# A change to a kernel

A Trainium2 kernel in Tile for eight cores. Each change is traced through the code before it is run; then its result is given, and at the end why.

## The inputs

From the reference program:

~~~python
D_MODEL = 1024
BATCH = 1
SEQ = 512
DEPTH = 1
DEC_BATCH = 1
DEC_SEQ = 1024
PAST_LEN = 128
HEAD_DIM = 64
HQ_A = 8
HKV_A = 2
H_B = 8
D_MIX = (HQ_A + H_B) * HEAD_DIM
SPLITS = (HQ_A * HEAD_DIM,
          HQ_A * HEAD_DIM + HKV_A * HEAD_DIM,
          HQ_A * HEAD_DIM + 2 * HKV_A * HEAD_DIM,
          HQ_A * HEAD_DIM + 2 * HKV_A * HEAD_DIM + H_B * HEAD_DIM,
          HQ_A * HEAD_DIM + 2 * HKV_A * HEAD_DIM + 2 * H_B * HEAD_DIM)
D_IN = HQ_A * HEAD_DIM + 2 * HKV_A * HEAD_DIM + 3 * H_B * HEAD_DIM
WINDOW = 128
BLK = 128
ROPE_THETA = 500000.0
ROT_DIM = HEAD_DIM // 4
GRID_W = 64
NA_ROWS = 8
NA_COLS = 16
NA_QROWS = 2
N_COLBLK = GRID_W // NA_COLS
KEY_COLS = 2 * NA_COLS
N_EXPERTS = 16
CAP_FACTOR = 2
D_EXPERT = 2 * D_MODEL
RMS_EPS = 1e-6
NEG_INF = -1e30
kernel_name = "hymba_window_natten_ec_moe_encoder"
_drawn_inputs = setup_float32
def setup_float32(seed: int = 0) -> dict:
    key = jax.random.key(0)
    ks = jax.random.split(key, 16)
    f32 = jnp.float32
    nrm = lambda k, shape, s: jax.random.normal(k, shape, f32) * s
    return {
        "x_prompt": nrm(ks[0], (BATCH, SEQ, D_MODEL), 1.0),
        "x_sample": nrm(ks[1], (DEC_BATCH, DEC_SEQ, D_MODEL), 1.0),
        "g_attn": 1.0 + nrm(ks[2], (DEPTH, D_MODEL), 0.01),
        "w_in": nrm(ks[3], (DEPTH, D_MODEL, D_IN), D_MODEL ** -0.5),
        "g_out_a": 1.0 + nrm(ks[4], (DEPTH, HQ_A * HEAD_DIM), 0.01),
        "g_out_b": 1.0 + nrm(ks[5], (DEPTH, H_B * HEAD_DIM), 0.01),
        "sink_a": nrm(ks[6], (DEPTH, HQ_A), 0.5),
        "rpb_b": nrm(ks[7], (DEPTH, H_B, 2 * NA_ROWS - 1, 2 * NA_COLS - 1), 0.1),
        "w_out": nrm(ks[8], (DEPTH, D_MIX, D_MODEL), D_MIX ** -0.5),
        "g_ffn": 1.0 + nrm(ks[9], (DEPTH, D_MODEL), 0.01),
        "w_router": nrm(ks[10], (DEPTH, D_MODEL, N_EXPERTS), D_MODEL ** -0.5),
        "w_gate": nrm(ks[11], (DEPTH, N_EXPERTS, D_MODEL, D_EXPERT), D_MODEL ** -0.5),
        "w_up": nrm(ks[12], (DEPTH, N_EXPERTS, D_MODEL, D_EXPERT), D_MODEL ** -0.5),
        "w_down": nrm(ks[13], (DEPTH, N_EXPERTS, D_EXPERT, D_MODEL), D_EXPERT ** -0.5),
        "g_final": 1.0 + nrm(ks[14], (D_MODEL,), 0.01),
    }
def setup_float32(seed=0):
    import zlib
    import numpy as np
    out = dict(_drawn_inputs(seed))
    spreads = {}
    factors = {'g_attn': 3.62,
     'g_out_a': 7.271,
     'g_out_b': 17.638,
     'sink_a': 64.0,
     'g_ffn': 6.211,
     'g_final': 32.886}
    for name, (base, spread) in spreads.items():
        noise = np.random.default_rng([zlib.crc32(name.encode()), seed]).standard_normal(out[name].shape)
        drawn = base * np.exp(spread * noise) if base else spread * noise
        out[name] = __import__('jax').numpy.asarray(drawn.astype(out[name].dtype))
    for name, factor in factors.items():
        out[name] = (out[name] * factor).astype(out[name].dtype)
    return out
def setup_inputs():
    return {k: jnp.asarray(v).astype(jnp.bfloat16) for k, v in setup_float32(0).items()}
~~~

## The kernel

This version passes the check below. Parts that the changes do not touch are left out, as marked.

~~~python
import numpy as np
import concourse.bass as bass
from concourse import mybir
BF = mybir.dt.bfloat16
FH = mybir.dt.float16
F32 = mybir.dt.float32
I32 = mybir.dt.int32
AF = mybir.ActivationFunctionType
ALU = mybir.AluOpType
AX = mybir.AxisListType
NEG = -1e30
EPS = 1e-6
CH = ("core_a", "core_b", "hbm")
GROUPS = [list(range(8))]
# ... lines 15 to 24 left out
def _consts():
# ... lines 26 to 41 left out
        for cc in range(64):
            J[g * 64 + 63 - cc, g * 64 + cc] = 1.0
    c["flip"] = J
    cm = np.zeros((128, 64))
# ... lines 46 to 49 left out
        cm[q] = NEG
        cm[q, cs:cs + 16] = 0.0
        rm[q, 8 if g == 0 else 0] = NEG
    c["colm"] = cm
    c["rowm"] = rm
    names, offs, parts, o = list(c), {}, [], 0
    for n in names:
        offs[n] = (o, c[n].shape[1])
        parts.append(c[n])
        o += c[n].shape[1]
    big = np.concatenate(parts, axis=1).astype(np.float32)
# ... lines 61 to 64 left out
    ib = np.concatenate([np.repeat(rs, 2, axis=1), rp], axis=1).astype(np.int32)
    tokid = np.broadcast_to(np.arange(1024)[None, :], (128, 1024)).astype(np.float32)
# ... lines 67 to 69 left out
    cs_, sn_ = np.cos(ang), np.sin(ang)
    cst = np.concatenate([np.concatenate([cs_, cs_], 0), np.concatenate([sn_, sn_], 0)], axis=1).astype(np.float32)
    return big, offs, fbig, ib, tokid, cst
def kernel(tc, ins, outs):
    nc = tc.nc
    big, offs, fbig, ibig, tokid_np, cst = _consts()
    d_big = nc.inline_tensor(big, name="cbig")
    d_f = nc.inline_tensor(fbig, name="cf")
    d_i = nc.inline_tensor(ibig, name="ci")
    d_t = nc.inline_tensor(tokid_np, name="ctok")
    d_cs = nc.inline_tensor(cst, name="ccs")
    pad = nc.dram_tensor("rpbpad", [1, 1024], BF)
    hd = {"p": nc.dram_tensor("hdp", [512, 1024], FH), "s": nc.dram_tensor("hds", [1024, 1024], FH)}
    SY, DA = mybir.DependencyClass.Sync, mybir.DependencyReason.DATA
    import contextlib
    es = contextlib.ExitStack()
    with es:
        cp = es.enter_context(tc.sbuf_pool(name="const", bufs=1))
# ... lines 88 to 93 stand in the diff
            return ps.tile([128, 512 if dt == F32 else 1024], dt, name=tag, tag=tag, bufs=2 if tag == "tb" else 1)
        def coll(out, in_, pattern, kind, stream=None):
            with tc.collective(replica_groups=GROUPS, shared_outs=[out], sems=1, stream=stream) as cc:
# ... lines 97 to 104 stand in the diff
        nc.scalar.preload_act_table_set("natural_log_exp_and_others")
        def pace(inst, mark):
# ... lines 107 to 114 stand in the diff
        iota, iota64 = CF[:, 128:129], CF[:, 129:130]
        ident_t = cp.tile([128, 128], BF, name="ident")
        identh = cp.tile([128, 128], FH, name="identh")
        nc.vector.tensor_copy(identh[:], identf)
        nc.vector.tensor_copy(ident_t[:], identf)
        ident = ident_t[:]
        ones = cp.tile([128, 128], BF, name="ones")
        nc.gpsimd.memset(ones[:], 1.0)
        gload = cp.tile([16, 128], BF, name="gload")
        nc.scalar.dma_start(out=gload[0:8, :], in_=ins["g_attn"][0].rearrange("(k p) -> k p", p=128))
        nc.scalar.dma_start(out=gload[8:16, 0:64], in_=ins["g_out_a"][0].rearrange("(k p) -> k p", p=64))
        nc.scalar.dma_start(out=gload[8:16, 64:128], in_=ins["g_out_b"][0].rearrange("(k p) -> k p", p=64))
        eps = cp.tile([128, 1], F32, name="eps")
        nc.vector.memset(eps[:], EPS)
# ... lines 129 to 153 stand in the diff
        nc.vector.tensor_copy(gT[:], gps[:, 0:16])
        def rstd_of(ssq, n, scale):
            ln = sp.tile([128, 1], F32, name="ln")
            r = sp.tile([128, 1], F32, name="rstd")
            ACT(out=ln[:n], in_=ssq, func=AF.Ln, bias=eps[:n], scale=scale)
            ACT(out=r[:n], in_=ln[:n], func=AF.Exp, scale=-0.5)
# ... lines 160 to 184 stand in the diff
            nc.sync.dma_start(out=T[g * 64:(g + 1) * 64], in_=src)
        sink = cp.tile([128, 1], BF, name="sink")
        nc.sync.dma_start(out=sink[:], in_=ins["sink_a"][0:1, 0:1].broadcast_to([128, 1]))
        CI = cp.tile([128, 24], I32, name="CI")
        gffn = cp.tile([128, 1024], BF, name="gffn")
# ... lines 190 to 196 stand in the diff
            if ch == 0:
                return xall["p"][:, k, :, :]
            return xall["s"][:, 4 * (ch - 1):4 * ch, k, :]
        qmarks = []
        def qkv(ch):
            o = ch * 512
            pq = pst("tb")
            for k in range(8):
                mm(pq[:], wi[:, k, 0:128], xrhs(ch, k), start=(k == 0), stop=(k == 7))
            ACT(out=qA[0:64, o:o + 512], in_=pq[0:64], func=AF.Copy, scale=0.125)
            TS(out=qB[64:128, o:o + 512], in0=pq[64:128], scalar1=0.125, scalar2=None, op0=ALU.mult)
            yield
            pk = pst("tb")
            for k in range(8):
# ... lines 211 to 218 stand in the diff
                mm(rp[:], cc_["rot"], dst[:, o:o + 512], start=True, stop=True)
                TT(out=t1[:, a], in0=rp[0:16], in1=CS[:, 1, o:o + 512], op=ALU.mult)
            yield
            TT(out=QK[0:16, :, o:o + 512], in0=t1[:], in1=t2[:], op=ALU.add)
            for half in range(2):
                pv = pst("tb")
                for i2 in range(2):
                    i = half * 2 + i2
                    for k in range(8):
                        if ch == 0:
                            l = xall["p"][:, k, 2 * i:2 * i + 2, :].rearrange("p a t -> p (a t)")
                        else:
                            l = xall["s"][:, 4 * (ch - 1) + i, k, :]
                        mm(pv[:, i2 * 128:(i2 + 1) * 128], l, wi[:, k, 256:384], start=(k == 0), stop=(k == 7))
                nc.vector.tensor_copy(vS[:, 4 * ch + 2 * half:4 * ch + 2 * half + 2, :], pv[:, 0:256].rearrange("p (a t) -> p a t", a=2))
                yield
        def drain(g):
            for _ in g:
                pass
# ... lines 238 to 246 stand in the diff
                         (gfin[:], ins["g_final"].rearrange("(a d) -> a d", a=1).broadcast_to([128, 1024])),
# ... lines 248 to 255 stand in the diff
                if mark is not None:
                    pace(i, mark)
        def load_gu(e, which, q, mark=None):
            t = wtile()
            w = ins["w_gate" if which == 0 else "w_up"][0, e, :, q * 512:(q + 1) * 512].rearrange("(k p) f -> p k f", p=128)
            wsplit(t, lambda h_: w[:, 4 * h_:4 * h_ + 4, :], 4, mark)
            return t
        def load_d(e, q, pool=None, mark=None):
            t = wtile(pool)
            w = ins["w_down"][0, e, q * 512:(q + 1) * 512, :].rearrange("(k p) d -> p k d", p=128)
            wsplit(t, lambda h_: w[:, 2 * h_:2 * h_ + 2, :], 2, mark)
            return t
        W = {}
# ... lines 269 to 280 stand in the diff
            nm, n, nb, tb, vb = ("p", idx, 4, 0, 0) if idx < 4 else ("s", idx - 4, 8, 512, 4)
            rows = nb * 2
            q0 = tb + n * 128
            lo, hi = max(0, n - 1), min(nb - 1, n + 1)
            NA = (hi - lo + 1) * 128
            r0 = 2 * n
            if rows > 8 and 4 <= r0 <= rows - 6:
                ks, nk, bias = r0 - 4, 9, Ti[:, :, :]
            else:
                ks = 0 if r0 < 4 or rows == 8 else rows - 8
                st = ks - r0 + 7
                nk, bias = 8, T[:, st:st + 8, :]
            k0 = tb + ks * 64
            d = nk - 8
            s_ = psc()
            if d:
                mm(s_[:, 448:512], qB[:, q0:q0 + 128], kT[:, k0:k0 + 64], start=True, stop=False)
                mm(s_[:, 448:512], cc_["flip"], bias[:, 0, :], start=False, stop=True)
            mm(s_[:, 0:NA], qA[:, q0:q0 + 128], kT[:, tb + lo * 128: tb + lo * 128 + NA], start=True, stop=False)
            if n > 0:
                mm(s_[:, 0:128], ident, cc_["mprev"], start=False, stop=False)
            if n < nb - 1:
                mm(s_[:, NA - 128:NA], ident, cc_["mnext"], start=False, stop=False)
            mm(s_[:, NA:NA + 1], ident, sink[:], start=False, stop=True)
            mm(s_[:, 512:1024], qB[:, q0:q0 + 128], kT[:, k0 + d * 64:k0 + d * 64 + 512], start=True, stop=False)
            mm(s_[:, 512:1024], cc_["flip"], bias[:, d:d + 8, :], start=False, stop=True)
            NB = nk * 64
            g = idx // 4
            if idx % 4 == 0:
                grp[g] = dict(den=sp.tile([128, 2, 4], F32, name="den"))
            den = grp[g]["den"]
            mA = sp.tile([128, 1], F32, name="mA", bufs=3)
            mB = sp.tile([128, 1], F32, name="mB", bufs=3)
            nc.vector.tensor_reduce(out=mA[:], in_=s_[:, 0:NA + 1], axis=AX.X, op=ALU.max, negate=True)
            nc.vector.tensor_reduce(out=mB[:], in_=s_[:, 1024 - NB:1024], axis=AX.X, op=ALU.max, negate=True)
            PA = sp.tile([128, 385], FH, name="PA", bufs=3)
            ACT(out=PA[:, 0:NA + 1], in_=s_[:, 0:NA + 1], func=AF.Exp, bias=mA[:], accum_out=den[:, 0, idx % 4:idx % 4 + 1])
            PB = PBs[idx % NPB]
            attn_marks.append(ACT(out=PB[:, 0:NB], in_=s_[:, 1024 - NB:1024], func=AF.Exp, bias=mB[:], accum_out=den[:, 1, idx % 4:idx % 4 + 1]))
            return dict(g=g, idx=idx, PA=PA, PB=PB, tA=NA // 128, tB=4 + d, lo=lo, ks=ks, vb=vb)
        def tail(b):
            tA, tB = b["tA"], b["tB"]
            pt_ = pst("ta", FH)
            for i in range(tA):
                nc.tensor.transpose(pt_[:, i * 128:(i + 1) * 128], b["PA"][:, i * 128:(i + 1) * 128], identh[:])
            PT = sp.tile([128, 1024], FH, name="PT", bufs=3)
            w = (tA + tB) * 128
            for i in range(tB):
                j = tA + i
                nc.tensor.transpose(pt_[:, j * 128:(j + 1) * 128], b["PB"][:, i * 128:(i + 1) * 128], identh[:])
            if b["idx"] % 2:
                nc.vector.tensor_copy(PT[:, 0:w], pt_[:, 0:w])
            else:
                ACT(out=PT[:, 0:w], in_=pt_[:, 0:w], func=AF.Copy)
            b["PT"] = PT
        def pv(b):
            tA, tB, PT, g = b["tA"], b["tB"], b["PT"], grp[b["g"]]
            i4 = b["idx"] % 4
            if i4 == 0:
                g["po"] = pst("po")
            po = g["po"]
            c0 = i4 * 128
            for i in range(tA):
                mm(po[:, c0:c0 + 64], PT[:, i * 128:(i + 1) * 128], vS[:, b["vb"] + b["lo"] + i, 0:64], start=(i == 0), stop=(i == tA - 1))
            for i in range(tB):
                j = tA + i
                mm(po[:, c0 + 64:c0 + 128], PT[:, j * 128:(j + 1) * 128], vS[:, b["vb"] + b["ks"] // 2 + i, 64:128], start=(i == 0), stop=(i == tB - 1))
            if i4 == 3:
                rd = sp.tile([128, 2, 4], F32, name="rd")
                nc.vector.reciprocal(rd[:], g["den"][:])
                ob = sp.tile([128, 4, 2, 64], FH, name="ob", bufs=1)
                TT(out=ob[:], in0=po[:].rearrange("p (n a d) -> p n a d", n=4, a=2),
                   in1=rd[:].rearrange("p a n -> p n a").unsqueeze(3).broadcast_to([128, 4, 2, 64]), op=ALU.mult)
                g["ob"] = ob
        def gfinish(gi):
            ob = grp[gi]["ob"]
            ot = pst("ta", FH)
            for i in range(4):
                nc.tensor.transpose(ot[:, i * 128:(i + 1) * 128], ob[:, i].rearrange("p a d -> p (a d)"), identh[:])
            dst = oT["p"][:].rearrange("p a t -> p (a t)") if gi == 0 else oT["s"][:, (gi - 1) * 4:gi * 4, :].rearrange("p a t -> p (a t)")
            ACT(out=dst, in_=ot[:, 0:512], func=AF.Copy)
        x2, hh, res = {}, {}, {}
        def post(nm):
# ... lines 364 to 374 stand in the diff
                mm(pn[:, 0:n], bones[:], sq[:, k, :], start=(k == 0), stop=(k == 7))
            lnt = sp.tile([128, 128], F32, name="lnt", bufs=1)
            rsb = sp.tile([128, 128], FH, name="rsb", bufs=1)
            ACT(out=lnt[:, 0:n], in_=pn[:, 0:n], func=AF.Ln, bias=eps[:], scale=1.0 / 512)
            ACT(out=rsb[:, 0:n], in_=lnt[:, 0:n], func=AF.Exp, scale=-0.5)
# ... lines 380 to 393 stand in the diff
            ssq = sp.tile([128, 1], F32, name="ssq")
            TT(out=ssq[:n], in0=ss2[:n, 0:1], in1=ss2[:n, 1:2], op=ALU.add)
            r = rstd_of(ssq[:n], n, 1.0 / 1024)
            h = cp.tile([n, 1024], FH, name="h" + nm)
            for c in range(2):
                cs_ = slice(c * 512, (c + 1) * 512)
                STT(out=h[:, cs_], in0=x2_[:, cs_], scalar=r[:n], in1=gffn[:n, cs_], op0=ALU.mult, op1=ALU.mult)
            x2[nm], hh[nm] = x2_, h
            yield
            hp = cp
            hT = sp.tile([128, 8, 128], FH, name="hT", bufs=1)
            for c in range(2):
                tp = pst("tb", FH)
# ... lines 407 to 409 left out
                if nm == "p":
# ... lines 411 to 416 left out
            yield
            pl = pst("tb")
            for k in range(8):
                mm(pl[:, 0:16], hT[:, k, :], wr[:, k, :], start=(k == 0), stop=(k == 7))
            lm = sp.tile([128, 1], F32, name="lm")
            nc.vector.tensor_reduce(out=lm[:], in_=pl[:, 0:16], axis=AX.X, op=ALU.max, negate=True)
            ex = sp.tile([128, 8, 2], F32, name="ex")
            sm = sp.tile([128, 1], F32, name="sm")
            ACT(out=ex[:].rearrange("p a b -> p (a b)"), in_=pl[:, 0:16], func=AF.Exp, bias=lm[:], accum_out=sm[:])
            rs_ = sp.tile([128, 1], F32, name="rs_")
            nc.vector.reciprocal(rs_[:], sm[:])
            ne = 1 if nm == "p" else 2
            af = cp.tile([128, 8, ne], F32, name="af" + nm)
            ao = cp.tile([128, 8, ne], F32, name="ao" + nm)
            if nm == "s":
                TS(out=af[:], in0=ex[:], scalar1=rs_[:], scalar2=None, op0=ALU.mult)
            else:
                for e in range(2):
                    pr = slice(e * 64, (e + 1) * 64)
                    TS(out=af[pr], in0=ex[pr, :, e:e + 1], scalar1=rs_[pr], scalar2=None, op0=ALU.mult)
            coll(ao[:], af[:], "R p S e -> S p R e", "rearrange", nm)
            coll(hd[nm][:], h[:], "R p f -> S (R p) f", "repeat", "h" + nm)
            yield
            yield
            key = cp.tile([128, 8, ne], F32, name="key" + nm)
            TS(out=key[:], in0=ao[:], scalar1=1e-30, scalar2=None, op0=ALU.max)
            kf = key[:].rearrange("p a b -> p (a b)").bitcast(I32)
            km = STT(out=kf, in0=kf, scalar=-1024, in1=CI[:, 16:24] if nm == "p" else CI[:, 0:16], op0=ALU.bitwise_and, op1=ALU.bitwise_or)
            if nm == "p":
                yield from rank_p(key)
# ... lines 447 to 459 stand in the diff
                    kk = c * 4 + k
                    nc.tensor.transpose(tp[:, k * 128:(k + 1) * 128], gx[:, kk * 128:(kk + 1) * 128], identh[:])
                src = tp[:, 0:512].rearrange("p (k t) -> p k t", k=4)
                if c == 0:
                    nc.vector.tensor_copy(xe[:, 0:4, :], src)
                else:
# ... lines 466 to 472 stand in the diff
                    pr = slice(q * 64, (q + 1) * 64)
                    nc.tensor.transpose(kr[pr, i * 64:(i + 1) * 64], key[pr, i, 0:1].broadcast_to([64, 64]), identf[pr, pr])
            ACT(out=krs, in_=kr[:], func=AF.Copy)
# ... lines 476 to 482 stand in the diff
                    yield
            sj = sp.tile([128, 512], FH, name="sj", bufs=1)
            ixf = sp.tile([128, 2], F32, name="ixf")
# ... lines 486 to 502 stand in the diff
                    for i in range(4):
                        nc.tensor.transpose(kr[:, i * 128:(i + 1) * 128], key[:, half * 4 + i, e:e + 1].broadcast_to([128, 128]), identf)
                    ACT(out=krs[e][:, half * 512:(half + 1) * 512], in_=kr[:], func=AF.Copy)
            rk = [psc(), psc()]
            sgn = []
            def count(e, i, g, last):
# ... lines 509 to 519 stand in the diff
            def index(e, sc0, sc1):
                sj = sp.tile([128, 512], FH, name="sj", bufs=1)
                ixf = sp.tile([128, 2], F32, name="ixf")
                for half, sc in ((0, sc0), (1, sc1)):
                    hs = slice(half * 512, (half + 1) * 512)
# ... lines 525 to 540 stand in the diff
                count(1, 4 + i, sgn[i], i == 3)
# ... lines 542 to 644 stand in the diff
                for f in range(16):
# ... lines 646 to 670 stand in the diff
        nc.vector.tensor_copy(yp[:, 0:512], tp[:, 0:512])
# ... lines 672 to 691 stand in the diff
                pd = pst("tb")
                pds.append(pd)
                for f in range(16):
                    c0 = (f % 4) * 1024 + q * 256
                    mm(pd[:, 0:256], hid[e][:, f, 64:192], W["d", e, f // 4][:, c0:c0 + 256], start=(f == 0), stop=(f == 15))
            qs = slice(q * 256, (q + 1) * 256)
            nc.vector.tensor_copy(ys[0][:, qs], pds[0][:, 0:256])
            ACT(out=ys[1][:, qs], in_=pds[1][:, 0:256], func=AF.Copy)
        def S(q):
            qs = slice(q * 256, (q + 1) * 256)
            Y = YQ[q % 2]
            for g in range(2):
                s_ = psc()
                for i4 in range(4):
                    i = g * 4 + i4
                    for e in range(2):
                        mm(s_[:, i4 * 256:(i4 + 1) * 256], res["Cs", e][:, i * 128:(i + 1) * 128], ys[e][:, qs], start=(e == 0), stop=(e == 1))
                nc.vector.tensor_copy(Y[:, g * 4:g * 4 + 2, :], s_[:, 0:512].rearrange("p (i d) -> p i d", i=2))
                ACT(out=Y[:, g * 4 + 2:g * 4 + 4, :], in_=s_[:, 512:1024].rearrange("p (i d) -> p i d", i=2), func=AF.Copy)
            coll(YI[q], Y[:], "R p S f -> S p R f", "rearrange", ("s", "hs")[q % 2])
        def R(q):
            qs = slice(q * 256, (q + 1) * 256)
            pz = pst("ta")
            for i in range(8):
                mm(pz[:, 0:256], ident, YI[q][:, i, :], start=(i == 0), stop=(i == 7))
            z = x2["s"][:, qs]
            TT(out=z, in0=pz[:, 0:256], in1=z, op=ALU.add)
            ACT(out=jk[:, qs], in_=z, func=AF.Square, accum_out=sss[:, q:q + 1])
        def Sp():
            for g in range(4):
                s_ = psc()
                for d2 in range(2):
                    d = g * 2 + d2
                    mm(s_[:, d2 * 512:(d2 + 1) * 512], yp[:, d * 128:(d + 1) * 128], res["Cp", 0][:], start=True, stop=True)
                nc.vector.tensor_copy(Yp[:, g * 2, :], s_[:, 0:512])
                ACT(out=Yp[:, g * 2 + 1, :], in_=s_[:, 512:1024], func=AF.Copy)
            coll(Ypi, Yp.rearrange("p k (s t) -> p k s t", s=8), "R p k S t -> S p R k t", "rearrange", "p")
        def Rp():
            ssp = sp.tile([128, 2], F32, name="ss2")
            z = x2["p"]
            for c in range(2):
# ... lines 733 to 736 left out
                cs_ = slice(c * 512, (c + 1) * 512)
# ... lines 738 to 759 left out
~~~

## The check

Each version is built for the chip and then run in the instruction-level simulator with its race detector on. The run must end, and the outputs must be finite and agree with the reference within bounds. A version can fail by a data race, a semaphore race, a deadlock, NaN or inf, wrong values, a read of memory that it has not written, or a refusal by the build. The simulator fills memory that was never written with NaN and refuses most reads of bytes that still belong to an earlier tile. Tile gives a tile its slot at its first write; tiles of one tag take their slots in the order in which the code first writes them, while other ready work may be reordered; a deadlock over slots is found when the kernel is built.

## Change 1, to the kernel above

~~~diff
--- before.py
+++ after.py
@@ -88,6 +88,9 @@
         wp = es.enter_context(tc.sbuf_pool(name="wring", bufs=8))
         ps = es.enter_context(tc.psum_pool(name="ps", bufs=1))
         sp = es.enter_context(tc.sbuf_pool(name="small", bufs=2))
+        bg = es.enter_context(tc.sbuf_pool(name="big", bufs=1))
+        def B(shape, dt, name, off, bufs=1):
+            return bg.tile(shape, dt, name=name, tag=name, offset=int(off * 1024), bufs=bufs)
         def psc(dt=F32):
             return ps.tile([128, 1024 if dt == F32 else 2048], dt, name="sc", tag="sc", bufs=2)
         def pst(tag, dt=F32):
@@ -97,8 +100,6 @@
                 (r,) = cc.sems
                 inc = cc.remote_dma_broadcast_einops(out, in_, remote_sem=r, **{kind: pattern})
                 cc.wait_inc(r, inc, acquire=[out])
-        ET = mybir.EngineType
-        es.enter_context(tc.manual_schedule(engines={ET.PE, ET.Activation, ET.DVE, ET.SP}))
         mm = nc.tensor.matmul
         TT, TS, STT = nc.vector.tensor_tensor, nc.vector.tensor_scalar, nc.vector.scalar_tensor_tensor
         ACT = nc.scalar.activation
@@ -107,8 +108,8 @@
             tc.add_manual_dep(inst.ins, mark.ins.name, mybir.DependencyInfo(SY, DA), reason="pace")
         xs = cp.tile([128, 1024], BF, name="xs")
         xp = cp.tile([64, 1024], BF, name="xp")
+        nc.sync.dma_start(out=xs[:], in_=ins["x_sample"][0])
         nc.sync.dma_start(out=xp[:], in_=ins["x_prompt"][0])
-        nc.sync.dma_start(out=xs[:], in_=ins["x_sample"][0])
         CF = cp.tile([128, 132], F32, name="CF")
         nc.scalar.dma_start(out=CF[:], in_=d_f[:])
         identf = CF[:, 0:128]
@@ -129,25 +130,23 @@
         zt = cp.tile([1, 1024], BF, name="zt")
         nc.vector.memset(zt[:], 0.0)
         nc.sync.dma_start(out=pad[:], in_=zt[:])
-        ees = contextlib.ExitStack()
-        early = ees.enter_context(tc.sbuf_pool(name="early", bufs=1))
         pid = nc.sync.partition_id()
         kvh = pid // 4
-        wi = early.tile([128, 8, 384], BF, name="wi")
+        wi = B([128, 8, 384], BF, "wi", 24)
         wsrc = ins["w_in"][0].rearrange("(k p) e -> p k e", p=128)
         for j, (base, idx) in enumerate([(0, pid), (768, pid), (512, kvh), (1280, pid), (640, kvh), (1792, pid)]):
             nc.sync.dma_start(out=wi[:, :, j * 64:(j + 1) * 64], in_=wsrc[:, :, bass.ds(idx * 64 + base, 64)])
         nc.sync.dma_start(out=pad[0:1, 128:128 + 465], in_=ins["rpb_b"][0, 0:1].rearrange("a r c -> a (r c)"))
-        C = early.tile([128, big.shape[1]], BF, name="C")
-        CS = early.tile([16, 2, 1536], BF, name="CS")
+        C = B([128, big.shape[1]], BF, "C", 72)
+        CS = B([16, 2, 1536], BF, "CS", 30)
         cc_ = {n: C[:, o:o + w] for n, (o, w) in offs.items()}
         bones = cp.tile([128, 128], BF, name="bones")
-        QK = early.tile([128, 2, 1536], FH, name="QK")
+        QK = B([128, 2, 1536], FH, "QK", 60)
         qA, kT = QK[:, 0, :], QK[:, 1, :]
-        qB = early.tile([128, 1536], FH, name="qB")
+        qB = B([128, 1536], FH, "qB", 66)
         nc.vector.memset(qA[64:128, :], 0.0)
         nc.vector.memset(qB[0:64, :], 0.0)
-        vS = early.tile([128, 12, 128], FH, name="vS")
+        vS = B([128, 12, 128], FH, "vS", 69)
         gps = pst("ta", BF)
         nc.tensor.transpose(gps[:, 0:16], gload[0:16, :], ident[0:16, 0:16])
         gT = cp.tile([128, 16], F32, name="gT")
@@ -160,25 +159,25 @@
             return r
         xall = {}
         tmark = None
-        for nm, xt, n in (("p", xp, 64), ("s", xs, 128)):
-            junk = early.tile([128, 1024], BF, name="junk", tag="junk")
+        for nm, xt, n in (("s", xs, 128), ("p", xp, 64)):
+            junk = B([128, 1024], BF, "junk", 90)
             ssq = sp.tile([128, 1], F32, name="ssq")
             ACT(out=junk[:n], in_=xt[:], func=AF.Square, accum_out=ssq[:n])
             r = rstd_of(ssq[:n], n, 1.0 / 1024)
-            xn = early.tile([128, 1024], FH, name="xn" + nm, tag="xm", bufs=2)
+            xn = B([128, 1024], FH, "xm", 86, 2)
             TS(out=xn[:n], in0=xt[:], scalar1=r[:n], scalar2=None, op0=ALU.mult)
             tp = pst("tb", FH)
             for k in range(8):
                 nc.tensor.transpose(tp[:, k * n:(k + 1) * n], xn[:n, k * 128:(k + 1) * 128], identh[:n, :n])
-            xT = early.tile([128, 8, n], FH, name="xT" + nm)
+            xT = B([128, 8, n], FH, "xT" + nm, 36 if nm == "s" else 38)
             tmark = TT(out=xT[:], in0=tp[:, 0:8 * n].rearrange("p (k t) -> p k t", k=8),
                        in1=gT[:, 0:8].unsqueeze(2).broadcast_to([128, 8, n]), op=ALU.mult)
-            xa = early.tile([128, 8, 8, n], FH, name="xa" + nm)
+            xa = B([128, 8, 8, n], FH, "xa" + nm, 0 if nm == "s" else 16)
             coll(xa[:], xT[:], "R p k t -> S p k R t" if nm == "p" else "R p k t -> S p R k t", "repeat", nm)
             xall[nm] = xa
         nc.gpsimd.dma_start(out=C[:], in_=d_big[:])
         nc.gpsimd.dma_start(out=CS[:], in_=d_cs[:].rearrange("p (a t) -> p a t", a=2))
-        T = early.tile([128, 16, 64], BF, name="T")
+        T = B([128, 16, 64], BF, "T", 74)
         pt = pad[:, :]
         for g in range(2):
             src = bass.AP(tensor=pt.tensor, offset=pt.offset + 128 - 31 * g - 48, ap=[[1, 64], [31, 16], [1, 64]])
@@ -190,7 +189,7 @@
         gfin = cp.tile([128, 1024], BF, name="gfin")
         wr = cp.tile([128, 8, 16], BF, name="wr")
         tokid = cp.tile([128, 1024], FH, name="tokid")
-        wo = early.tile([128, 8, 1024], BF, name="wo")
+        wo = B([128, 8, 1024], BF, "wo", 44)
         woh = wo[:].bitcast(FH)
         wos = ins["w_out"][0].rearrange("(a r p) d -> a p r d", a=2, p=64)
         def xrhs(ch, k):
@@ -211,8 +210,8 @@
                 mm(pk[:], wi[:, k, 128:256], xrhs(ch, k), start=(k == 0), stop=(k == 7))
             qmarks.append(ACT(out=kT[:, o:o + 512], in_=pk[:], func=AF.Copy))
             yield
-            t1 = sp.tile([16, 2, 512], FH, name="rt1", bufs=1)
-            t2 = sp.tile([16, 2, 512], FH, name="rt2", bufs=1)
+            t1 = B([16, 2, 512], FH, "rt1", 39)
+            t2 = B([16, 2, 512], FH, "rt2", 41)
             nc.gpsimd.tensor_tensor(out=t2[:], in0=QK[0:16, :, o:o + 512], in1=CS[:, 0, o:o + 512].unsqueeze(1).broadcast_to([16, 2, 512]), op=ALU.mult)
             for a, dst in ((0, qA), (1, kT)):
                 rp = pst("tb")
@@ -238,9 +237,8 @@
         def step(g, k=1):
             for _ in range(k):
                 next(g, None)
-        drain(qkv(0))
         TT(out=T[:], in0=T[:], in1=cc_["colm"].unsqueeze(1).broadcast_to([128, 16, 64]), op=ALU.add)
-        Ti = early.tile([128, 9, 64], BF, name="Ti")
+        Ti = B([128, 9, 64], BF, "Ti", 76)
         TT(out=Ti[:], in0=T[:, 3:12, :], in1=cc_["rowm"].unsqueeze(2).broadcast_to([128, 9, 64]), op=ALU.add)
         for dst, src in ((wo[0:64], wos[0]), (wo[64:128], wos[1]), (CI[:], d_i[:]),
                          (gffn[:], ins["g_ffn"][0:1, :].broadcast_to([128, 1024])),
@@ -248,8 +246,10 @@
                          (wr[:], ins["w_router"][0].rearrange("(k p) e -> p k e", p=128))):
             pace(nc.sync.dma_start(out=dst, in_=src), tmark)
         widx = [0]
-        def wtile(pool=None):
-            return (pool or wp).tile([128, 4096], BF, name="w", tag="w")
+        def wtile(d0=None):
+            if d0:
+                return B([128, 4096], BF, "wd0", 44, 4)
+            return wp.tile([128, 4096], BF, name="w", tag="w")
         def wsplit(out, src, kk, mark):
             for hh_ in range(2):
                 i = nc.sync.dma_start(out=out[:, hh_ * 2048:(hh_ + 1) * 2048], in_=src(hh_))
@@ -269,12 +269,12 @@
         NPB = 3
         PBs = []
         for i in range(NPB):
-            pb = early.tile([128, 640], FH, name=f"PB{i}")
+            pb = B([128, 640], FH, f"PB{i}", 78 + 1.25 * i)
             nc.gpsimd.memset(pb[:, 576:640], 0.0)
             PBs.append(pb)
-        pace(nc.gpsimd.dma_start(out=tokid[:], in_=d_t[:]), qmarks[0])
+        pace(nc.gpsimd.dma_start(out=tokid[:], in_=d_t[:]), tmark)
         nc.vector.tensor_copy(bones[:], cc_["bones"])
-        oT = {"p": early.tile([128, 8, 64], FH, name="oTp"), "s": early.tile([128, 8, 128], FH, name="oTs")}
+        oT = {"p": B([128, 8, 64], FH, "oTp", 84), "s": B([128, 8, 128], FH, "oTs", 82)}
         attn_marks = []
         grp = {}
         def scores(idx):
@@ -364,11 +364,11 @@
             n = 64 if nm == "p" else 128
             N = 8 * n
             xt = xp if nm == "p" else xs
-            mT = early.tile([128, 1024], FH, name="mT" + nm, tag="xm", bufs=2)[:, 0:8 * n].rearrange("p (k t) -> p k t", k=8)
+            mT = B([128, 1024], FH, "xm", 86, 2)[:, 0:8 * n].rearrange("p (k t) -> p k t", k=8)
             coll(mT, oT[nm][:], "R p S t -> S p R t", "rearrange", nm)
             yield
             yield
-            sq = early.tile([128, 1024], BF, name="sq" + nm, tag="junk")[:, 0:8 * n].rearrange("p (k t) -> p k t", k=8)
+            sq = B([128, 1024], BF, "junk", 90)[:, 0:8 * n].rearrange("p (k t) -> p k t", k=8)
             TT(out=sq, in0=mT, in1=mT, op=ALU.mult)
             pn = pst("tb")
             for k in range(8):
@@ -380,14 +380,14 @@
             TT(out=mT, in0=mT, in1=rsb[:, 0:n].unsqueeze(1).broadcast_to([128, 8, n]), op=ALU.mult)
             yield
             x2_ = cp.tile([n, 1024], F32, name="x2" + nm)
-            junk = early.tile([128, 1024], BF, name="junk", tag="junk")
+            junk = B([128, 1024], BF, "junk", 90)
             ss2 = sp.tile([128, 2], F32, name="ss2")
             for c in range(2):
                 py = pst("tb")
                 cs_ = slice(c * 512, (c + 1) * 512)
                 for k in range(8):
                     mm(py[:n], mT[:, k, :], woh[:, k, cs_], start=(k == 0), stop=(k == 7))
-                TT(out=x2_[:, cs_], in0=py[:n], in1=xt[:, cs_], op=ALU.add)
+                res["x2" + nm] = TT(out=x2_[:, cs_], in0=py[:n], in1=xt[:, cs_], op=ALU.add)
                 ACT(out=junk[:n, cs_], in_=x2_[:, cs_], func=AF.Square, accum_out=ss2[:n, c:c + 1])
                 if c == 0:
                     yield
@@ -447,13 +447,13 @@
             else:
                 res["keymark"] = km
                 yield from rank_s(key)
-        def gather(nm, e, ix, pool, **kw):
-            gx = pool.tile([128, 1024], FH, name="gx" + nm, **kw)
+        def gather(nm, e, ix):
+            gx = B([128, 1024], FH, "xm", 86, 2) if nm == "p" else B([128, 1024], FH, "gxs", 20, 2)
             nc.gpsimd.indirect_dma_start(out=gx[:], out_offset=None, in_=hd[nm][:],
                                          in_offset=bass.IndirectOffsetOnAxis(ap=ix[:, :1], axis=0))
             return gx
-        def xe_of(nm, e, gx, pool):
-            xe = pool.tile([128, 8, 128], FH, name="xe" + nm + str(e), bufs=1)
+        def xe_of(nm, e, gx):
+            xe = cp.tile([128, 8, 128], FH, name="xep") if nm == "p" else B([128, 8, 128], FH, f"xes{e}", 24 + 2 * e)
             for c in range(2):
                 tp = pst("tb", FH)
                 for k in range(4):
@@ -466,7 +466,7 @@
                     ACT(out=xe[:, 4:8, :], in_=src, func=AF.Copy)
             res["xe" + nm, e] = xe
         def rank_p(key):
-            krs = early.tile([128, 1024], BF, name="krsp", tag="junk")[:].bitcast(F32)
+            krs = B([128, 1024], BF, "junk", 90)[:].bitcast(F32)
             kr = pst("tb")
             for i in range(8):
                 for q in range(2):
@@ -476,7 +476,7 @@
             yield
             rk = pst("tb")
             for i in range(8):
-                G = early.tile([128, 512], BF, name="G", bufs=3)
+                G = B([128, 512], BF, "Gp", 76, 3)
                 TS(out=G[:], in0=krs, scalar1=key[:, i, 0:1], scalar2=None, op0=ALU.is_lt)
                 mm(rk[:], bones[:], G[:], start=(i == 0), stop=(i == 7))
                 if i % 3 == 2:
@@ -486,17 +486,16 @@
             STT(out=sj[:], in0=rk[:], scalar=iota64, in1=tokid[:, 0:512], op0=ALU.is_equal, op1=ALU.mult, accum_out=ixf[:, 0:1])
             ix = sp.tile([128, 1], I32, name="ix")
             nc.vector.tensor_copy(ix[:], ixf[:, 0:1])
-            gx = gather("p", 0, ix, early, tag="xm", bufs=2)
+            gx = gather("p", 0, ix)
             cm = cp.tile([128, 512], BF, name="Cp0")
             STT(out=cm[:], in0=rk[:], scalar=iota64, in1=krs, op0=ALU.is_equal, op1=ALU.mult)
             res["Cp", 0] = cm
             yield
             yield
-            xe_of("p", 0, gx, cp)
+            xe_of("p", 0, gx)
             yield
         def rank_s(key):
-            t2 = pools["t2"]
-            krs = [t2.tile([128, 1024], F32, name=f"krs{e}") for e in range(2)]
+            krs = [B([128, 1024], F32, f"krs{e}", 4 * e) for e in range(2)]
             for e in range(2):
                 for half in range(2):
                     kr = pst("tb")
@@ -509,11 +508,11 @@
                 for half in range(2):
                     mm(rk[e][:, half * 512:(half + 1) * 512], ones[:], g[:, half * 512:(half + 1) * 512], start=(i == 0), stop=last)
             for i in range(4, 8):
-                g = t2.tile([128, 1024], BF, name="Sg", bufs=4)
+                g = B([128, 1024], BF, "Sg", 8, 4)
                 ACT(out=g[:], in_=krs[1][:], func=AF.Sign, scale=-1.0, bias=key[:, i, 1:2])
                 sgn.append(g)
             for i in range(8):
-                g = t2.tile([128, 1024], BF, name="G", bufs=2)
+                g = B([128, 1024], BF, "Gs", 16, 2)
                 TS(out=g[:], in0=krs[0][:], scalar1=key[:, i, 0:1], scalar2=None, op0=ALU.is_lt)
                 count(0, i, g, i == 7)
             ixs = []
@@ -525,16 +524,16 @@
                     STT(out=sj[:], in0=rk[e][:, hs], scalar=sc, in1=tokid[:, hs], op0=ALU.is_equal, op1=ALU.mult, accum_out=ixf[:, half:half + 1])
                 ix = sp.tile([128, 1], I32, name="ix")
                 TT(out=ix[:], in0=ixf[:, 0:1], in1=ixf[:, 1:2], op=ALU.add)
-                return gather("s", e, ix, t2, bufs=2)
+                return gather("s", e, ix)
             def weigh(e, sc0, sc1):
-                cm = late.tile([128, 1024], BF, name=f"Cs{e}", bufs=1)
+                cm = B([128, 1024], BF, f"Cs{e}", 28 + 2 * e)
                 for half, sc in ((0, sc0), (1, sc1)):
                     hs = slice(half * 512, (half + 1) * 512)
                     STT(out=cm[:, hs], in0=rk[e][:, hs], scalar=sc, in1=krs[e][:, hs], op0=ALU.is_equal, op1=ALU.mult)
                 res["Cs", e] = cm
             gx0 = index(0, iota, iota)
             for i in range(4):
-                g = t2.tile([128, 1024], BF, name="G", bufs=2)
+                g = B([128, 1024], BF, "Gs", 16, 2)
                 TS(out=g[:], in0=krs[1][:], scalar1=key[:, i, 1:2], scalar2=2.0, op0=ALU.is_lt, op1=ALU.mult)
                 count(1, i, g, False)
             for i in range(4):
@@ -542,103 +541,58 @@
             gx1 = index(1, CF[:, 130:131], CF[:, 131:132])
             weigh(0, iota, iota)
             yield
-            xe_of("s", 0, gx0, late)
+            xe_of("s", 0, gx0)
             yield
             weigh(1, CF[:, 130:131], CF[:, 131:132])
-            xe_of("s", 1, gx1, late)
-        def gu_p0():
-            pg, pu = psc(), psc()
-            for q in range(4):
-                for a, pp in ((0, pg), (1, pu)):
-                    for f in range(4):
-                        for k in range(8):
-                            c0 = k * 512 + f * 128
-                            o0 = (q * 4 + f) * 64
-                            mm(pp[:, o0:o0 + 64], W[0, a, q][:, c0:c0 + 128], res["xep", 0][:, k, 0:64], start=(k == 0), stop=(k == 7))
-                    yield
-            res["gu0"] = (pg, pu)
-        def act_p0():
-            pg, pu = res["gu0"]
-            for half in range(2):
-                hs = slice(half * 512, (half + 1) * 512)
-                sg = late.tile([128, 512], F32, name="sg", bufs=2)
-                ACT(out=sg[:], in_=pg[:, hs], func=AF.Silu)
-                TT(out=hid[0][:, half * 8:half * 8 + 8, 0:64], in0=sg[:].rearrange("p (f t) -> p f t", f=8),
-                   in1=pu[:, hs].rearrange("p (f t) -> p f t", f=8), op=ALU.mult)
-        pools = {}
-        fill = qkv(1)
-        chain = None
-        blk = []
-        def close(i):
-            pv(blk[i])
-            if i % 4 == 3:
-                gfinish(blk[i]["g"])
-        for idx in range(12):
-            blk.append(scores(idx))
-            if idx in (1, 2):
-                for k in range(idx * 4 - 4, idx * 4):
-                    TS(out=woh[:, k, :], in0=wo[:, k, :], scalar1=gT[:, 8 + k:9 + k], scalar2=None, op0=ALU.mult)
-            if idx > 0:
-                tail(blk[idx - 1])
-            if idx == 4:
-                fill = qkv(2)
-            step(fill, 2 if idx < 4 else 3)
-            if idx > 1:
-                close(idx - 2)
-                if idx == 5:
-                    chain = post("p")
-            if idx == 3 or idx == 5:
-                drain(fill)
-            if chain is not None:
-                step(chain, 2 if idx > 5 else 1)
-            if idx < 8:
-                W[0, idx % 2, idx // 2] = load_gu(0, idx % 2, idx // 2, attn_marks[idx])
-        close(10)
-        tail(blk[11])
-        step(chain, 1)
-        close(11)
-        schain = post("s")
-        step(schain)
-        drain(chain)
-        f0 = gu_p0()
-        step(f0, 2)
-        step(schain, 2)
-        step(f0, 1)
-        step(schain, 2)
-        step(f0, 2)
-        step(schain)
-        step(f0)
-        ees.close()
-        late = es.enter_context(tc.sbuf_pool(name="late", bufs=4, reuse_waits="tile"))
-        tes = contextlib.ExitStack()
-        pools["t2"] = tes.enter_context(tc.sbuf_pool(name="tmp", bufs=1, reuse_waits="tile"))
-        step(schain)
-        hid = [late.tile([128, 16, 192], BF, name=f"hid{e}", bufs=1) for e in range(2)]
-        drain(f0)
-        act_p0()
-        step(schain, 2)
-        for q in range(4):
-            W["d", 0, q] = load_d(0, q, late, res["keymark"])
-        drain(schain)
-        tes.close()
-        late2 = es.enter_context(tc.sbuf_pool(name="late2", bufs=1, reuse_waits="tile"))
-        for q in range(4):
+            xe_of("s", 1, gx1)
+        def wscale():
+            for k in range(8):
+                TS(out=woh[:, k, :], in0=wo[:, k, :], scalar1=gT[:, 8 + k:9 + k], scalar2=None, op0=ALU.mult)
+        def attention(idx):
+            b = scores(idx)
+            tail(b)
+            pv(b)
+            if idx % 4 == 3:
+                gfinish(b["g"])
+        drain(qkv(1))
+        drain(qkv(2))
+        for idx in range(4, 12):
+            attention(idx)
+            W[0, idx % 2, (idx - 4) // 2] = load_gu(0, idx % 2, (idx - 4) // 2, attn_marks[-1])
+            if idx == 5:
+                wscale()
+        drain(post("s"))
+        drain(qkv(0))
+        for idx in range(4):
+            attention(idx)
+        drain(post("p"))
+        hid = [B([128, 16, 192], BF, f"hid{e}", 32 + 6 * e) for e in range(2)]
+        def silu_mul(s_, e, f0, nf, t0, nt):
+            w = nf * nt
+            sg = B([128, 512], F32, "sg", 94, 2)
+            ACT(out=sg[:, 0:w], in_=s_[:, 0:w], func=AF.Silu)
+            TT(out=hid[e][:, f0:f0 + nf, t0:t0 + nt], in0=sg[:, 0:w].rearrange("p (f t) -> p f t", f=nf),
+               in1=s_[:, 512:512 + w].rearrange("p (f t) -> p f t", f=nf), op=ALU.mult)
+        def gate_up(e, q, f0, nf, x, t0, nt):
             s_ = psc()
             for a in range(2):
-                for f in range(4):
+                for f in range(nf):
                     for k in range(8):
-                        c0 = k * 512 + f * 128
-                        o0 = a * 512 + f * 128
-                        mm(s_[:, o0:o0 + 128], W[0, a, q][:, c0:c0 + 128], res["xes", 0][:, k, :], start=(k == 0), stop=(k == 7))
-            sg = late.tile([128, 512], F32, name="sg", bufs=2)
-            ACT(out=sg[:], in_=s_[:, 0:512], func=AF.Silu)
-            TT(out=hid[0][:, q * 4:q * 4 + 4, 64:192], in0=sg[:].rearrange("p (f t) -> p f t", f=4),
-               in1=s_[:, 512:1024].rearrange("p (f t) -> p f t", f=4), op=ALU.mult)
+                        c0 = k * 512 + (f0 + f) * 128
+                        o0 = a * 512 + f * nt
+                        mm(s_[:, o0:o0 + nt], W[e, a, q][:, c0:c0 + 128], x[:, k, 0:nt], start=(k == 0), stop=(k == 7))
+            silu_mul(s_, e, q * 4 + f0, nf, t0, nt)
+        for q in range(4):
+            W["d", 0, q] = load_d(0, q, True, res["x2p"])
+        for q in range(4):
+            gate_up(0, q, 0, 4, res["xes", 0], 64, 128)
+        for q in range(4):
+            gate_up(0, q, 0, 4, res["xep", 0], 0, 64)
             W[1, 0, q], W[1, 1, q] = load_gu(1, 0, q), load_gu(1, 1, q)
-        x1 = late2.tile([128, 8, 192], FH, name="x1", bufs=1)
+        x1 = B([128, 8, 192], FH, "x1", 79)
         nc.gpsimd.tensor_copy(x1[:, :, 0:64], res["xep", 0][:, :, 64:128])
         nc.gpsimd.tensor_copy(x1[:, :, 64:192], res["xes", 1][:])
-        yT = late2.tile([128, 8, 128], BF, name="yT", bufs=1)
+        yT = B([128, 8, 128], BF, "yT", 82)
         def down_p(e):
             pd = pst("po")
             for d in range(8):
@@ -646,25 +600,14 @@
                     c0 = (f % 4) * 1024 + d * 128
                     mm(pd[:, d * 64:(d + 1) * 64], W["d", e, f // 4][:, c0:c0 + 128], hid[e][:, f, 0:64], start=(f == 0), stop=(f == 15))
             nc.vector.tensor_copy(yT[:, :, e * 64:(e + 1) * 64], pd[:].rearrange("p (d t) -> p d t", d=8))
+        down_p(0)
         for q in range(4):
             for fh in range(2):
-                s_ = psc()
-                for a in range(2):
-                    for f in range(2):
-                        for k in range(8):
-                            c0 = k * 512 + (fh * 2 + f) * 128
-                            o0 = a * 512 + f * 192
-                            mm(s_[:, o0:o0 + 192], W[1, a, q][:, c0:c0 + 128], x1[:, k, :], start=(k == 0), stop=(k == 7))
-                sg = late.tile([128, 512], F32, name="sg", bufs=2)
-                ACT(out=sg[:, 0:384], in_=s_[:, 0:384], func=AF.Silu)
-                f0_ = q * 4 + fh * 2
-                TT(out=hid[1][:, f0_:f0_ + 2, :].rearrange("p a t -> p (a t)"), in0=sg[:, 0:384], in1=s_[:, 512:896], op=ALU.mult)
+                gate_up(1, q, fh * 2, 2, x1, 0, 192)
             W["d", 1, q] = load_d(1, q)
-            if q == 0:
-                down_p(0)
         nc.scalar.preload_act_table_set("natural_log_exp_and_others")
         down_p(1)
-        yp = late2.tile([128, 1024], BF, name="yp", bufs=1)
+        yp = B([128, 1024], BF, "yp", 84)
         tp = pst("ta", BF)
         for d in range(8):
             nc.tensor.transpose(tp[:, d * 128:(d + 1) * 128], yT[:, d, :], ident)
@@ -672,20 +615,20 @@
         ACT(out=yp[:, 512:1024], in_=tp[:, 512:1024], func=AF.Copy)
         def fin(nm, z, ssq, n):
             r = rstd_of(ssq, n, 1.0 / 1024)
-            o = late2.tile([n, 1024], BF, name="o" + nm)
-            oall = late2.tile([128, 8, 1024], BF, name="oall" + nm, tag="oall", bufs=1)[0:n]
+            o = B([n, 1024], BF, "o" + nm, 92)
+            oall = B([128, 8, 1024], BF, "oall", 8)[0:n]
             dst = outs[0 if nm == "p" else 1][0].rearrange("(r p) f -> p r f", p=n)
             STT(out=o[:], in0=z, scalar=r[:n], in1=gfin[:n], op0=ALU.mult, op1=ALU.mult)
             coll(oall, o[:], "R p f -> S p R f", "repeat", nm)
             nc.sync.dma_start(out=dst, in_=oall)
-        ys = [late2.tile([128, 1024], BF, name=f"ys{e}", bufs=1) for e in range(2)]
-        YQ = [late2.tile([128, 8, 256], BF, name=f"YQ{q}", tag="YQ", bufs=2) for q in range(2)]
+        ys = [B([128, 1024], BF, f"ys{e}", 86 + 2 * e) for e in range(2)]
+        YQ = [B([128, 8, 256], BF, f"YQ{q}", 4 * q) for q in range(2)]
         Yp = wtile()[:].rearrange("p (k t) -> p k t", k=8)
         Ypi = wtile()[:].rearrange("p (r k t) -> p r k t", r=8, k=8)
         yi2 = [wtile() for _ in range(2)]
         YI = [yi2[q // 2][:, (q % 2) * 2048:(q % 2) * 2048 + 2048].rearrange("p (r f) -> p r f", r=8) for q in range(4)]
         sss = sp.tile([128, 4], F32, name="sss", bufs=1)
-        jk = late.tile([128, 512], F32, name="sg", bufs=2)[:].bitcast(BF)
+        jk = B([128, 1024], BF, "jk", 90)
         def D(q):
             pds = []
             for e in range(2):
~~~

### Trace

1. Hunks in order.
- A pool `big` and the helper `B(shape, dt, name, off, bufs)` put each tile at a fixed KiB offset per partition.
- `manual_schedule` for PE, Activation, DVE and SP goes.
- The loads of `xs` and `xp` swap; the `early` tiles (`wi`, `C`, `CS`, `QK`, `qB`, `vS`) get offsets.
- The norm loop handles "s" first; `xas` is at 0, `xap` at 16.
- `T`, `wo`, `rt1`, `rt2`, `Ti`, `PB`, `oT`, `xm` and `junk` get offsets; the early `drain(qkv(0))` goes.
- `wtile(True)` makes `wd0` at 44 with 4 slots; `tokid` is paced on `tmark`.
- `post` stores `res["x2"+nm]`. `gather`, `xe_of`, `rank_p` and `rank_s` use `B`.
- The driver becomes qkv(1), qkv(2), attention 4 to 11, post("s"), qkv(0), attention 0 to 3, post("p").
- The expert gate and up matmuls go through `gate_up`; the `late`, `tmp` and `late2` tiles get offsets.

2. First-phase map, in KiB: `xas` is 8·8·128·2 B = 16, so 0–16. `xap` is 8·8·64·2 B = 8, so 16–24. `wi` is 8·384·2 B = 6, so 24–30. `CS` is 30–36, `xTs` 36–38, `xTp` 38–39, `rt1` 39–41, `rt2` 41–43, `wo` 44–60, `QK` 60–66, `qB` 66–69, `vS` 69–72, `C` from 72, `T` 74–76, `Ti` 76–77.125, PB0 to PB2 78–81.75, `oTs` 82–84, `oTp` 84–85, `xm` 86–90, `junk` 90–92. No two of these overlap if `C` has at most 1024 columns; its full column list is partly left out.

3. Second-phase map: `krs` 0–8, `Sg` 8–16, `Gs` two slots 16–20, `gxs` two slots 20–24, `xes` 24–28, `Cs` 28–32, `hid` 32–44, `wd0` 44–76, `Gp` 76–79, `x1` 79–82, `yT` 82–84, `yp` 84–86, `ys` 86–90, `jk` 90–92, `o` 92–94, `sg` 94–98. These reuse first-phase bytes, so each first write needs the older tile to be finished with.

4. `krs` and `Sg` against `xas` (0–16): readers of `xall["s"]` are qkv(1) and qkv(2), both drained ahead of post("s"). Those bytes are free in code order.

5. `Gs` against `xap` (16–24): who reads `xap`, and when? `xrhs(ch, k)` returns `xall["p"][:, k, :, :]` only for ch == 0, and the V part reads `xall["p"]` also only for ch == 0. That is `drain(qkv(0))`, now written after `drain(post("s"))`. But post("s") runs `yield from rank_s(key)`, whose loop does `g = B([128, 1024], BF, "Gs", 16, 2)` and `TS(out=g[:], in0=krs[0][:], ...)`. So `Gs` slot 0 (16–18) is first written, in code order, while `xap` still has its reads to come. `gxs` (20–24) has the same conflict, and `xes0` (24–26) and `xes1` (26–28) lie on `wi`, whose first 128 columns qkv(0) also reads.

6. Can the order rescue it? With `manual_schedule` gone, Tile may bring qkv(0) forward if it is ready. Its inputs `xap`, `wi` and `CS` do not depend on rank_s. Its first instruction, though, writes `pq = pst("tb")`, and the "tb" tag has two slots filled in code order. Earlier in code order on that tag are post("s")'s `pn`, `py`, `tp`, `pl`, rank_s's four `kr`, then two `tp` for each of `xe_of("s", 0, gx0)` and `xe_of("s", 1, gx1)`. Thus `pq` of qkv(0) cannot take a slot until those four `tp` tiles have been first written.

7. Follow the first such `tp`. It is written by `nc.tensor.transpose(..., gx[:, ...], identh[:])`. `gx0` comes from `index(0, iota, iota)`, which gathers by `ix`; `ix` comes from the STT reading `rk[0]`. `rk[0]` needs `count(0, i, g, i == 7)` for i = 0 to 7. At i = 0, `g` is `Gs` slot 0, bytes 16–18. That slot needs `xap` released, and the release depends on every accessor of `xap`, the matmuls of qkv(0) included. Those need `pq`, a "tb" slot, which comes after `tp`. The circle closes: Gs → xap release → qkv(0) matmuls → pq → tp of xe_of → gx0 → rk[0] → Gs.

8. Is a second "tb" slot a way out? No: the limit is the order of first writes, and `tp` precedes `pq` whatever number of slots is free. At the middle trip i = 4, slot 0 would be reused again; at i = 7 the count would end. Neither trip is reached, because i = 0 has no slot.

9. Could the overlap across tags be ignored instead? Then `Gs` would overwrite `xap`, and qkv(0) would read another tile's bytes. The printed lines do not show how `offset=` is accounted for; slot accounting by release leads to the circle, and the other reading would end as a stale read.

10. Remaining places. `Gp` over `Ti` and `PB0`: rank_p runs inside post("p"), after all twelve attention blocks. `wd0` over `wo` to `T`: its loads are issued after post("p") and paced on `res["x2p"]`, the add that follows the last `woh` matmul. `hid` (32–44) covers `CS` and `rt1`/`rt2`, whose last use is in qkv(0), before post("p"). These are ordered the right way.

11. `gate_up`: for nt = 128, nf = 4 the gate fills columns 0–511 and the up half 512–1023, one bank each. For nt = 192, nf = 2 it fills 0–383 and 512–895. For nt = 64 it is 0–255 and 512–767. No output crosses a 2 KiB bank, and `x[:, k, 0:nt]` fits all three operands.

12. Space: `big` reaches 98 KiB and `wring` 64 KiB. The total with the const and small pools is not formed here.

13. Weighing: the reordering moved the prompt's projection behind the sample's ranking, yet the ranking's scratch was laid over the prompt's gathered activations and `wi`. The circular wait in step 7 does not depend on timing, so it should come up when the build schedules the kernel. The stale read of step 9 is the lesser possibility. The forecast is a deadlock over slots.

Verdict before the run: it deadlocks (chance of passing: 5 in 100).

### Result

The version deadlocked.

~~~text
concourse.bass_interp.DeadlockException: Deadlock detected!
Tile w_1647 (needed by I-1648, InstDMACopy from kernel.py::255) is waiting for a slot of tag 'w' (without tag= or offset=, a tile's tag is its name) of pool 'wring' (bufs=8); all of that tag's slots are held by w_401, w_435, w_481, w_529, w_569, w_607, w_641, w_682.
Tile Gs_820 (needed by I-821, InstTensorScalarPtr from kernel.py::516) is waiting for a slot of tag 'Gs' (without tag= or offset=, a tile's tag is its name) of pool 'big' (bufs=2); live tiles on the bytes of that tag's free slots: xap_199.
If the tiles on a line above must be live at the same time, raise bufs= for their tag or give some of them another tag.
If tiles on the same bytes must be live at the same time, give one of them other bytes, for example with offset= or a larger ring window.
Core 0, ins I-822, InstMatmult from kernel.py::509 deadlocked waiting for instruction I-821, InstTensorScalarPtr from kernel.py::516 to complete in instruction I-822
Core 0, ins I-823, InstMatmult from kernel.py::509 deadlocked waiting for instruction I-821, InstTensorScalarPtr from kernel.py::516 to complete in instruction I-823
Core 0, ins I-823, InstMatmult from kernel.py::509 deadlocked waiting for instruction I-822, InstMatmult from kernel.py::509 to start in instruction I-823
Core 0, ins I-825, InstTensorScalarPtr from kernel.py::516 deadlocked waiting for instruction I-821, InstTensorScalarPtr from kernel.py::516 to start in instruction I-825
Core 0, ins I-826, InstMatmult from kernel.py::509 deadlocked waiting for instruction I-822, InstMatmult from kernel.py::509 to start in instruction I-826
Core 0, ins I-827, InstMatmult from kernel.py::509 deadlocked waiting for instruction I-823, In
~~~

## Trying a fix

Step 7 found it: `Gs_820` (I-821) waits for slots whose bytes `xap_199` holds. The ring wait of `w_1647` is downstream. qkv(0) must precede the ranking in code order, which also frees `wi` and `CS`, overlaid by `xes` and `Cs`. The message is cut at its end.

~~~diff
--- before.py
+++ after.py
@@ -562,6 +562,6 @@
             if idx == 5:
                 wscale()
+        drain(qkv(0))
         drain(post("s"))
-        drain(qkv(0))
         for idx in range(4):
             attention(idx)
~~~

All readers of `xap`, `wi` and `CS` now come before rank_s, so `Gs`, `gxs`, `xes` and `Cs` find their bytes released. Prompt attention still needs only bytes from 44 KiB up, which the sample's ranking leaves alone. The ring gets its first slots back after gate_up of the prompt's q = 0. No space is added. The remaining risk is a race or wrong ordering in the rescheduled kernel that the deadlock hid. Chance of passing: 80 in 100.

The patched version was refused by the build.

~~~text
(Matmult: I-1228)Source Kernel "test_kernel:timed_kernel"File "kernel.py",line 474 [INTERNAL_ERROR] [NCC_IBIR151] PSUM partition on transpose matrix multiplication outputs must be 0, got partition 64 instead! - Please open a support ticket at https:/issues/new. You may also be able to obtain more information using the 'XLA_IR_DEBUG' and 'XLA_HLO_DEBUG' environment variables.
~~~

### A second try, on top of the first

The deadlock is gone: the kernel was scheduled, and a build refusal that it hid now shows. NCC_IBIR151 names matmul I-1228 from line 474, in `rank_p`: a transpose writing `kr[pr, i * 64:(i + 1) * 64]`. For q = 1, `pr` is 64:128, so the output starts at partition 64, where this rule allows only 0. The kernel before change 1 has the same line and passes; which changed line exposes it, likely the dropped `manual_schedule`, the message does not say. The repair tried here supplies the same 64 broadcast rows per expert from transposes that start at partition 0. A full 128 by 128 transpose puts both experts' keys on every row, and the copy out can take each half's block. No other printed transpose output starts elsewhere.

~~~diff
--- before.py
+++ after.py
@@ -468,10 +468,12 @@
         def rank_p(key):
             krs = B([128, 1024], BF, "junk", 90)[:].bitcast(F32)
-            kr = pst("tb")
-            for i in range(8):
+            for half in range(2):
+                kr = pst("tb")
+                for i in range(4):
+                    nc.tensor.transpose(kr[:, i * 128:(i + 1) * 128], key[:, half * 4 + i, 0:1].broadcast_to([128, 128]), identf)
                 for q in range(2):
                     pr = slice(q * 64, (q + 1) * 64)
-                    nc.tensor.transpose(kr[pr, i * 64:(i + 1) * 64], key[pr, i, 0:1].broadcast_to([64, 64]), identf[pr, pr])
-            ACT(out=krs, in_=kr[:], func=AF.Copy)
+                    ACT(out=krs[pr, half * 256:(half + 1) * 256].rearrange("p (i t) -> p i t", i=4),
+                        in_=kr[pr].rearrange("p (i t) -> p i t", i=4)[:, :, pr], func=AF.Copy)
             yield
             rk = pst("tb")
~~~

Every output now starts at partition 0, in the form that `rank_s` already builds with. Four transposes fill 512 fp32 columns, one bank; rows 0 to 63 take columns 0 to 63 of each block and rows 64 to 127 the rest, so `krs` holds the same values in the same order. Two `kr` tiles use the two "tb" slots in turn. A further refusal of the copies' patterns, or a race not yet reached, remains possible. Chance of passing: 77 in 100.

The patched version passed the check.

The run confirms both edits together; the transpose edit was not run alone, and the patched version was not run on a chip. The patch cures both faults in the check. It gives up one piece of the new order: the prompt's projection again precedes the sample's `post`, while sample attention stays first. That dropping `manual_schedule` exposed line 474 is a guess no printed run tests. The printed lines show no further place to mend.

## Why change 1 failed

The deciding rule for the deadlock: tiles of one tag are first written in code order, and a tile on reused bytes waits for the older tile's last reader. So a reader may not stand behind a tile that itself waits for it. The kernel before the change kept the two kinds of tile in separate pools, closed `early` before the pool of the sample's ranking was opened, and ran `drain(qkv(0))` before all attention.

With `qkv(0)` ahead of `post("s")` its `pq` precedes the `tp` tiles of the sample's `xe_of`. The offsets are unchanged: Tile still makes `Gs` wait for `xap`, and the new order lets that wait end.

The second fault has a rule of its own, as the build states it: the output of a transpose matmul starts at PSUM partition 0. Line 474 broke it for q = 1. Change 1 left that line alone and the kernel before it built, so the text of the line does not by itself decide the refusal; what made the build apply the rule is not shown. A full transpose keeps to it whatever the order around it.

On a chip. The build stops while the instructions are being ordered, so no program exists and nothing reaches a chip.

The trace in hindsight. The forecast was right. Step 7 decided it, with step 6 supplying the "tb" order. Step 3 overstates: `o` and `sg`, at 92 to 98 KiB, lie above every tile of its first-phase map and reuse none of those bytes. Its map also leaves out `YQ` at 0 to 8 KiB and `oall` at 8 to 24 KiB. Step 5 is incomplete: `wi`'s "first 128 columns" are not all, since `qkv(0)` also uses `wi[:, k, 128:256]` and `wi[:, k, 256:384]`. It also omits `Cs0` at 28 to 30 KiB on `wi`, and `Cs1` at 30 to 32 on `CS`; moving `qkv(0)` forward settles them and `gxs` too. The result settles the doubt of step 9: live tiles on shared bytes make a new tile wait. Step 2's limit on `C` rests on left-out lines and step 12 left the total open, but the patched version was built with both. The trace foresaw neither the stuck `wring` load nor the refusal of the transpose to partition 64, which the deadlock hid.

To carry over. When phases are reordered and tiles share bytes through fixed offsets, check that every reader of the older tile can run before the new tile's first write, counting the PSUM tags whose slots those readers take in code order.
